# A change to a kernel

A Trainium2 kernel in raw Bass for eight cores. Each change is traced through the code before it is run; then its result is given, and at the end why.

## The reference

~~~python
import math
import jax, jax.numpy as jnp
from jax import lax
import numpy as np
D_MODEL = 1024
BATCH = 8
SEQ = 2048
DEPTH = 2
F32 = jnp.float32
EPS = 1e-6
N_SUB = 3
D_FF = ((8 * D_MODEL // 3 + 127) // 128) * 128
FFN_RES_WEIGHT = 0.5
D_MIX = D_MODEL
POOL_WINDOWS = (2, 4, 8, 16)
N_POOL = len(POOL_WINDOWS)
POOL_WIDTH = D_MIX // 2
POOL_GD = POOL_WIDTH // N_POOL
SGU_WIDTH = D_MIX // 2
SGU_HEADS = 4
SGU_HD = SGU_WIDTH // SGU_HEADS
CHUNK = 128
SSM_WIDTH = D_MIX
SSM_GROUP = 16
SSM_GROUPS = SSM_WIDTH // SSM_GROUP
SSM_STATE = 64
DT_MIN = 1e-3
DT_MAX = 1e-1
N_EVEN = (DEPTH + 1) // 2
N_ODD = DEPTH // 2
kernel_name = 'hybrid_pool_sgu_s5_macaron_adaln'
def rmsnorm(x, g):
    xf = x.astype(F32)
    y = xf * lax.rsqrt(jnp.mean(xf * xf, axis=-1, keepdims=True) + EPS)
    return (y * g.astype(F32)).astype(x.dtype)
def sublayer(x, fn, mod_k, g_pre, g_post, res_weight):
    shift, scale, gate = mod_k[:, 0, None, :], mod_k[:, 1, None, :], mod_k[:, 2, None, :]
    h = rmsnorm(x, g_pre) * (1.0 + scale) + shift
    y = rmsnorm(fn(h), g_post)
    return x + res_weight * gate * y
def swiglu(h, w_in, w_out):
    a, b = jnp.split(h @ w_in, 2, axis=-1)
    return (jax.nn.silu(a) * b) @ w_out
def pool_mixer(a, w_group, ch_scale):
    s_len = a.shape[1]
    cs = jnp.cumsum(a.astype(F32), axis=1)
    pos = jnp.arange(1, s_len + 1, dtype=F32)[None, :, None]
    diffs = []
    for g, w in enumerate(POOL_WINDOWS):
        sl = slice(g * POOL_GD, (g + 1) * POOL_GD)
        c_g = cs[..., sl]
        lagged = jnp.pad(c_g, ((0, 0), (w, 0), (0, 0)))[:, :s_len]
        mean = (c_g - lagged) / jnp.minimum(pos, float(w))
        diffs.append(mean - a[..., sl].astype(F32))
    d = jnp.stack(diffs, axis=2).astype(a.dtype)
    y = jnp.einsum('bsgi,gio->bsgo', d, w_group)
    return y.reshape(a.shape) * ch_scale
def sgu_mixer(z, ln_g, ln_b, w_s, b_s):
    u, v = jnp.split(z, 2, axis=-1)
    bsz, s_len, _ = u.shape
    vf = v.astype(F32).reshape(bsz, s_len, SGU_HEADS, SGU_HD)
    mu = jnp.mean(vf, axis=-1, keepdims=True)
    var = jnp.mean(jnp.square(vf - mu), axis=-1, keepdims=True)
    vn = ((vf - mu) * lax.rsqrt(var + EPS)).reshape(bsz, s_len, SGU_WIDTH) * ln_g + ln_b
    vn = vn.astype(u.dtype).reshape(bsz, s_len // CHUNK, CHUNK, SGU_HEADS, SGU_HD)
    causal = jnp.tril(jnp.ones((CHUNK, CHUNK), dtype=bool))
    w = jnp.where(causal[None], w_s, 0.0)
    s = jnp.einsum('hts,bcshd->bcthd', w, vn) + b_s.T[None, None, :, :, None]
    return u * s.reshape(bsz, s_len, SGU_WIDTH)
def s5_mixer(u, lam_re, lam_im, b_re, b_im, c_re, c_im, d_skip, log_dt, w_glu):
    bsz, s_len, _ = u.shape
    lam = lax.complex(lam_re.astype(F32), lam_im.astype(F32))
    dt = jnp.exp(log_dt.astype(F32))[:, None]
    lam_bar = jnp.exp(lam * dt)
    bmat = lax.complex(b_re.astype(F32), b_im.astype(F32))
    b_bar = ((lam_bar - 1.0) / lam)[..., None] * bmat
    cmat = lax.complex(c_re.astype(F32), c_im.astype(F32))
    uf = u.astype(F32)
    ug = uf.reshape(bsz, s_len, SSM_GROUPS, SSM_GROUP).astype(jnp.complex64)
    bu = jnp.einsum('gpn,bsgn->bsgp', b_bar, ug)
    a_seq = jnp.broadcast_to(lam_bar, (1, s_len) + lam_bar.shape)
    def combine(left, right):
        a_l, x_l = left
        a_r, x_r = right
        return a_r * a_l, a_r * x_l + x_r
    _, states = lax.associative_scan(combine, (a_seq, bu), axis=1)
    y = jnp.einsum('gnp,bsgp->bsgn', cmat, states).real.reshape(bsz, s_len, SSM_WIDTH)
    y = y + d_skip.astype(F32) * uf
    g = jax.nn.gelu(y).astype(u.dtype)
    a, b = jnp.split(g @ w_glu, 2, axis=-1)
    return a * jax.nn.sigmoid(b)
def setup_inputs(seed: int = 0) -> dict:
    key = jax.random.key(seed)
    ks = iter(jax.random.split(key, 32))
    def nrm(shape, scale):
        return jax.random.normal(next(ks), shape, F32) * scale
    D = D_MODEL
    x = nrm((BATCH, SEQ, D), 1.0)
    c = nrm((BATCH, D), 1.0)
    ada_w = nrm((DEPTH, D, N_SUB * 3 * D), 0.5 * D ** -0.5)
    ada_b = nrm((DEPTH, N_SUB * 3 * D), 0.02)
    norm_pre = 1.0 + nrm((DEPTH, N_SUB, D), 0.02)
    norm_post = 1.0 + nrm((DEPTH, N_SUB, D), 0.02)
    ffn_w_in = nrm((DEPTH, 2, D, 2 * D_FF), D ** -0.5)
    ffn_w_out = nrm((DEPTH, 2, D_FF, D), D_FF ** -0.5)
    ab_w_in = nrm((N_EVEN, D, POOL_WIDTH + 2 * SGU_WIDTH), D ** -0.5)
    pool_w = nrm((N_EVEN, N_POOL, POOL_GD, POOL_GD), POOL_GD ** -0.5)
    pool_scale = 1.0 + nrm((N_EVEN, POOL_WIDTH), 0.1)
    sgu_ln_g = 1.0 + nrm((N_EVEN, SGU_WIDTH), 0.02)
    sgu_ln_b = nrm((N_EVEN, SGU_WIDTH), 0.02)
    sgu_w = nrm((N_EVEN, SGU_HEADS, CHUNK, CHUNK), 0.5 * CHUNK ** -0.5)
    sgu_b = 1.0 + nrm((N_EVEN, SGU_HEADS, CHUNK), 0.02)
    ab_w_out = nrm((N_EVEN, POOL_WIDTH + SGU_WIDTH, D), (POOL_WIDTH + SGU_WIDTH) ** -0.5)
    ssm_w_in = nrm((N_ODD, D, SSM_WIDTH), D ** -0.5)
    n_idx = jnp.arange(SSM_STATE, dtype=F32)
    ssm_lam_re = -0.5 + nrm((N_ODD, SSM_GROUPS, SSM_STATE), 0.01)
    ssm_lam_im = jnp.pi * n_idx + nrm((N_ODD, SSM_GROUPS, SSM_STATE), 0.01)
    ssm_b_re = nrm((N_ODD, SSM_GROUPS, SSM_STATE, SSM_GROUP), (2 * SSM_GROUP) ** -0.5)
    ssm_b_im = nrm((N_ODD, SSM_GROUPS, SSM_STATE, SSM_GROUP), (2 * SSM_GROUP) ** -0.5)
    ssm_c_re = nrm((N_ODD, SSM_GROUPS, SSM_GROUP, SSM_STATE), SSM_STATE ** -0.5)
    ssm_c_im = nrm((N_ODD, SSM_GROUPS, SSM_GROUP, SSM_STATE), SSM_STATE ** -0.5)
    ssm_d = nrm((N_ODD, SSM_WIDTH), 1.0)
    ssm_log_dt = jax.random.uniform(next(ks), (N_ODD, SSM_GROUPS), F32,
                                    math.log(DT_MIN), math.log(DT_MAX))
    ssm_w_glu = nrm((N_ODD, SSM_WIDTH, 2 * D), SSM_WIDTH ** -0.5)
    return {'x': x, 'c': c, 'ada_w': ada_w, 'ada_b': ada_b,
            'norm_pre': norm_pre, 'norm_post': norm_post,
            'ffn_w_in': ffn_w_in, 'ffn_w_out': ffn_w_out,
            'ab_w_in': ab_w_in, 'pool_w': pool_w, 'pool_scale': pool_scale,
            'sgu_ln_g': sgu_ln_g, 'sgu_ln_b': sgu_ln_b, 'sgu_w': sgu_w, 'sgu_b': sgu_b,
            'ab_w_out': ab_w_out, 'ssm_w_in': ssm_w_in,
            'ssm_lam_re': ssm_lam_re, 'ssm_lam_im': ssm_lam_im,
            'ssm_b_re': ssm_b_re, 'ssm_b_im': ssm_b_im,
            'ssm_c_re': ssm_c_re, 'ssm_c_im': ssm_c_im,
            'ssm_d': ssm_d, 'ssm_log_dt': ssm_log_dt, 'ssm_w_glu': ssm_w_glu}
def reference(x, c, ada_w, ada_b, norm_pre, norm_post, ffn_w_in, ffn_w_out,
              ab_w_in, pool_w, pool_scale, sgu_ln_g, sgu_ln_b, sgu_w, sgu_b, ab_w_out,
              ssm_w_in, ssm_lam_re, ssm_lam_im, ssm_b_re, ssm_b_im, ssm_c_re, ssm_c_im,
              ssm_d, ssm_log_dt, ssm_w_glu):
    cond = jax.nn.silu(c)
    for l in range(DEPTH):
        mod = (cond @ ada_w[l] + ada_b[l]).reshape(-1, N_SUB, 3, D_MODEL)
        i = l // 2
        x = sublayer(x, lambda h: swiglu(h, ffn_w_in[l, 0], ffn_w_out[l, 0]),
                     mod[:, 0], norm_pre[l, 0], norm_post[l, 0], FFN_RES_WEIGHT)
        if l % 2 == 0:
            def mix(h):
                z = h @ ab_w_in[i]
                y_a = pool_mixer(z[..., :POOL_WIDTH], pool_w[i], pool_scale[i])
                y_b = sgu_mixer(jax.nn.gelu(z[..., POOL_WIDTH:]), sgu_ln_g[i], sgu_ln_b[i],
                                sgu_w[i], sgu_b[i])
                return jnp.concatenate([y_a, y_b], axis=-1) @ ab_w_out[i]
        else:
            def mix(h):
                return s5_mixer(h @ ssm_w_in[i], ssm_lam_re[i], ssm_lam_im[i],
                                ssm_b_re[i], ssm_b_im[i], ssm_c_re[i], ssm_c_im[i],
                                ssm_d[i], ssm_log_dt[i], ssm_w_glu[i])
        x = sublayer(x, mix, mod[:, 1], norm_pre[l, 1], norm_post[l, 1], 1.0)
        x = sublayer(x, lambda h: swiglu(h, ffn_w_in[l, 1], ffn_w_out[l, 1]),
                     mod[:, 2], norm_pre[l, 2], norm_post[l, 2], FFN_RES_WEIGHT)
    return x
~~~

## The kernel

This version passes the check below. Parts that the changes do not touch are left out, as marked.

~~~python
import contextlib
import numpy as np
import concourse.bass as bass
import concourse.mybir as mybir
from concourse.bass_utils import run_bass_kernel_spmd
F32 = mybir.dt.float32
BF16 = mybir.dt.bfloat16
AF = mybir.ActivationFunctionType
ALU = mybir.AluOpType
D = 1024
S = 2048
HS = 1024
DFF = 2816
NM = 22
EPS = 1e-6
ENGS = ("pe", "act", "dve", "pool", "sp")
ORDER = [(0, 0, 0.5), (0, 1, 1.0), (0, 2, 0.5), (1, 0, 0.5), (1, 1, 1.0), (1, 2, 0.5)]
GRAN = 256
SLACK = 700.0
TABLE_SET = {AF.Silu: "silu", AF.Sin: "silu", AF.Ln: "nle", AF.Exp: "nle", AF.Gelu_apprx_tanh: "gelu", AF.Sigmoid: "sig"}
def heap_push(h, item):
    h.append(item)
    i = len(h) - 1
    while i > 0 and h[i] < h[(i - 1) // 2]:
        j = (i - 1) // 2
        h[i], h[j] = h[j], h[i]
        i = j
# ... lines 28 to 43 left out
class View:
    def __init__(self, ap, key, n, space, f32, far=False):
        self.ap, self.key, self.n, self.space, self.f32, self.far = ap, key, n, space, f32, far
class Prog:
    def __init__(self, nc):
        self.nc = nc
        self.ops = []
        self.last_w = {}
        self.readers = {}
        self.chan_last = {}
        self.batch_last = {}
    def granules(self, keys):
        out = []
        for name, lo, hi in keys:
            out.extend((name, g) for g in range(lo // GRAN, (hi + GRAN - 1) // GRAN))
        return out
# ... lines 60 to 93 left out
    def finish_batches(self):
        for o in self.ops:
            extra = set()
            for d in o["deps"]:
                p = self.ops[d]
                if p["chan"] is not None and not (o["chan"] == p["chan"] and o["batch"] == p["batch"]):
                    extra.add(self.batch_last[p["batch"]])
            o["deps"] |= extra
            if o["i"] in o["deps"]:
                raise ValueError("a batch waits for itself")
            if any(d > o["i"] for d in o["deps"]):
                raise ValueError("a batch is split by its reader")
# ... lines 106 to 170 left out
    def emit(self, final_wait_eng="sp"):
# ... lines 172 to 211 left out
        with contextlib.ExitStack() as st:
            esem = {e: st.enter_context(nc.semaphore("s_" + e)) for e in ENGS}
            csem = {c: st.enter_context(nc.semaphore("c_%d" % i)) for i, c in enumerate(total)}
            block = st.enter_context(nc.Block())
            def make(e):
                def body(eng):
                    for o in ops:
                        if o["eng"] != e:
                            continue
                        for key, val in waits[o["i"]]:
                            if key[0] == "chan":
                                eng.wait_ge(csem[key[1]], val)
                            else:
                                eng.wait_ge(esem[key[1]], self.ops[val]["cnt"])
                        inst = o["fn"](eng)
                        if o["chan"] is not None:
# ... lines 228 to 239 left out
class Sb:
    def __init__(self, handle, name, nbytes):
        self.name, self.nbytes = name, nbytes
        self.h = {True: handle, False: handle.bitcast(BF16)}
    def view(self, off, dims, f32, p0, np_):
        sz = 4 if f32 else 2
        if off % sz:
# ... lines 247 to 258 left out
        return View(ap, (self.name, lo * sz * fine, hi * sz * fine), n, "sb", f32, abs(dims[-1][0]) * sz >= 32)
    def f(self, off, dims, p0=0, np_=128):
        return self.view(off, dims, True, p0, np_)
    def b(self, off, dims, p0=0, np_=128):
        return self.view(off, dims, False, p0, np_)
def build():
    nc = bass.Bass("TRN2", target_bir_lowering=False)
    def din(name, shape):
        return nc.dram_tensor(name, list(shape), F32, kind="ExternalInput").ap()
# ... lines 268 to 298 left out
    Ud = [nc.dram_tensor("Ud_scr%d" % p, [8192, 128], BF16, kind="Internal").ap() for p in range(2)]
    Yd = [nc.dram_tensor("Yd_scr%d" % p, [8192, 128], BF16, kind="Internal").ap() for p in range(2)]
    Td = nc.dram_tensor("Td_scr", [128, 8192], BF16, kind="Internal").ap()
    Kd = nc.dram_tensor("Kd_scr", [16, 64 * 240], BF16, kind="Internal").ap()
    Bd = nc.dram_tensor("Bd_scr", [128, 8192], BF16, kind="Internal").ap()
    Cd = nc.dram_tensor("Cd_scr", [128, 8192], BF16, kind="Internal").ap()
    Xs = [nc.dram_tensor("Xs_scr%d" % p, [1024, 1024], F32, kind="Internal").ap() for p in range(2)]
    Ad = nc.dram_tensor("Ad_scr", [128, 672], F32, kind="Internal").ap()
    d_out = nc.dram_tensor("outT", [D, S], F32, kind="ExternalOutput").ap()
    st = contextlib.ExitStack()
    with st:
        def sb(name, nbytes):
            return Sb(st.enter_context(nc.sbuf_tensor(name, [128, nbytes // 4], F32)), name, nbytes)
        NRING = 5
        X = sb("xT_sb", 65536)
        U = sb("Ureg", 45056)
        Y = sb("Yreg", 32768)
        H = [sb("HA", 16384), sb("HB", 16384)]
        RING = sb("ring", NRING * 4096)
        SQ = sb("sqt", 2048)
        RS = sb("rstd", 8192)
        COND = sb("cond", 2048)
        CST = sb("consts", 3840)
        ps_t = st.enter_context(nc.psum_tensor("ps", [128, 4096], F32))
        ps_h = {True: ps_t, False: ps_t.bitcast(BF16)}
        def PS(bank, col=0, dims=((1, 512),), f32=True, p0=0, np_=128):
            w = 4096 if f32 else 8192
            per = w // 8
            ap = bass.AP(ps_h[f32], p0 * w + bank * per + col, [[w, np_]] + [list(d) for d in dims])
            n = 1
            for _, c in dims:
                n *= c
            hi = col + sum(s * (c - 1) for s, c in dims)
            return View(ap, ("ps", bank * GRAN, (bank + hi // per + 1) * GRAN), n, "ps", f32)
        P = Prog(nc)
        def keys(*views):
            return [v.key for v in views if isinstance(v, View)]
        def raw(v):
            return v.ap if isinstance(v, View) else v
        def rw(outs, ins):
            r = keys(*ins)
            return r, keys(*outs) + [k for k in r if k[0] == "ps"]
        def mm(o, l, r, start=True, stop=True, cls=0, after=(), slack=SLACK):
            P.op("pe", lambda e: e.matmul(o.ap, l.ap, r.ap, start=start, stop=stop), reads=keys(l, r), writes=keys(o),
                 cost=max(0.8 * l.n, r.n / 2.4 + 2.2) * (4 if r.f32 else 1), cls=cls, after=after, slack=slack)
        def tr(o, i, ident, cls=-1):
            P.op("pe", lambda e: e.transpose(o.ap, i.ap, ident.ap), reads=keys(i, ident), writes=keys(o), cost=120.0, cls=cls, slack=2500.0)
        def act(o, i, func, bias=0.0, scale=1.0, cls=1, after=()):
            r, w = rw([o], [i, bias, scale])
            c = 186.0 + 0.833 * i.n + (93.0 if isinstance(bias, View) else 0) + (93.0 if isinstance(scale, View) else 0)
            if i.far or o.far:
                c += 0.85 * i.n
            P.op("act", lambda e: e.activation(out=o.ap, in_=i.ap, func=func, bias=raw(bias), scale=raw(scale)),
                 reads=r, writes=w, cost=c, cls=cls, fset=TABLE_SET.get(func), after=after)
        def tt(o, a, b, op, cls=1):
            r, w = rw([o], [a, b])
            P.op("dve", lambda e: e.tensor_tensor(out=o.ap, in0=a.ap, in1=b.ap, op=op), reads=r, writes=w,
                 cost=(a.n * (1.75 if o.far else 1.0) + 151) / 0.96, cls=cls)
        def stt(o, a, s, b, op0, op1, cls=1):
            r, w = rw([o], [a, s, b])
            P.op("dve", lambda e: e.scalar_tensor_tensor(out=o.ap, in0=a.ap, scalar=raw(s), in1=b.ap, op0=op0, op1=op1),
                 reads=r, writes=w, cost=(a.n + 200) / 0.96, cls=cls)
        def ts(o, a, s1, s2, op0, op1=None, cls=1):
            r, w = rw([o], [a, s1, s2])
            if op1 is None:
                fn = lambda e: e.tensor_scalar(out=o.ap, in0=a.ap, scalar1=raw(s1), scalar2=None, op0=op0)
            else:
                fn = lambda e: e.tensor_scalar(out=o.ap, in0=a.ap, scalar1=raw(s1), scalar2=raw(s2), op0=op0, op1=op1)
            P.op("dve", fn, reads=r, writes=w, cost=(a.n / 2 + 151) / 0.96, cls=cls)
        def plus(o, a, b):
            P.op("pool", lambda e: e.tensor_tensor(out=o.ap, in0=a.ap, in1=b.ap, op=ALU.add), reads=keys(a, b), writes=keys(o),
                 cost=250.0 + 2.2 * a.n)
        def cp(o, a, cls=1):
            r, w = rw([o], [a])
            P.op("dve", lambda e: e.tensor_copy(out=o.ap, in_=a.ap), reads=r, writes=w, cost=(a.n / 2 + 151) / 0.96, cls=cls)
        def ms(o, val, cls=1):
            P.op("dve", lambda e: e.memset(o.ap, val), writes=keys(o), cost=(o.n + 100) / 0.96, cls=cls)
        def dma(q, o, i, chan, batch, nbytes, reads=(), writes=(), cls=1, tgt=0.0, after=()):
            P.op(q, lambda e: e.dma_start(out=raw(o), in_=raw(i)), reads=list(reads) + keys(i), writes=list(writes) + keys(o),
                 chan=chan, batch=batch, cost=530.0 if q == "pool" else 400.0, nbytes=nbytes, cls=cls, tgt=tgt, after=after)
        c_off = [0]
        def const(nbytes):
            o = c_off[0]
            c_off[0] += (nbytes + 63) // 64 * 64
            if c_off[0] > CST.nbytes:
                raise ValueError("consts")
            return o
# ... lines 386 to 394 left out
        def own(v, nm, i, n):
            v.key = (nm, i * GRAN, (i + n) * GRAN)
            return v
        def modc(s, i, n=1):
            v = CST.f(o_mod + (s * 24 + i) * 4, [[1, n]])
            return own(v, "mod0", i, n) if s == 0 else v
        def gsc(s, k, n=1):
            v = CST.f(o_gs + (s * 8 + k) * 4, [[1, n]])
            return own(v, "gs0", k, n) if s == 0 else v
        coefc = lambda s, k, n=1: CST.f(o_coef + (s * 8 + k) * 4, [[1, n]])
        x_at = lambda k, t, n=512: X.f((t // HS) * 32768 + k * 4096 + (t % HS) * 4, [[1, n]])
        h_at = lambda p, k, t, n=512: H[p].b(k * 2048 + t * 2, [[1, n]])
        y_at = lambda k, nn, n=512, yb=None: (yb or Y).f(k * 4096 + nn * 2048, [[1, n]])
# ... lines 408 to 410 left out
        def bat():
            batch_n[0] += 1
            return batch_n[0]
        def ring_load(src, n, f32=False, after=()):
            if f32:
                s = NRING - 1
            else:
                s = ring_n[0] % (NRING - 1)
                ring_n[0] += 1
            v = (RING.f if f32 else RING.b)(s * 4096, [[1, n]])
            dma("sp" if f32 else "pool", v, src, ("ring", s, f32), bat(), 128 * n * 4, after=after)
            return s
# ... lines 423 to 427 left out
        def load_x(n, after=()):
            b = bat()
            for k in range(8):
                dma("sp", x_at(k, n * 512), d_x[k * 128:(k + 1) * 128, n * 512:(n + 1) * 512], "x%d" % n, b, 262144, after=after)
        load_x(0)
        act(SQ.b(0, [[1, 1024]], 0, 1), crow, AF.Silu)
        for half in range(2):
            mm(PS(2 + half), CST.b(o_ones, [[1, 128]], 0, 1), SQ.b(half * 1024, [[1, 512]], 0, 1))
            act(COND.b(half * 1024, [[1, 512]]), PS(2 + half), AF.Copy, scale=1024.0)
        def mod_tile(s, mt, slot_view):
            l, sub, _ = ORDER[s]
            o = modc(s, mt)
            P.op("dve", lambda e: e.scalar_tensor_tensor(out=slot_view.ap, in0=slot_view.ap, scalar=1.0, in1=COND.b(0, [[1, 1024]]).ap,
                                                         op0=ALU.mult, op1=ALU.mult, accum_out=o.ap),
                 reads=keys(slot_view, COND.b(0, [[1, 1024]])), writes=keys(slot_view, o), cost=1400.0, cls=0, after=mark[7:8])
        def mod_fin(s, which):
            l, sub, rw_ = ORDER[s]
            ab = lambda lo, n: CST.f(o_adab + (l * 72 + sub * 24 + lo) * 4, [[1, n]])
            np_ = lambda o: CST.f(o + (l * 24 + sub * 8) * 4, [[1, 8]])
            if which == 0:
                tt(modc(s, 0, 16), modc(s, 0, 16), ab(0, 16), ALU.add)
                stt(gsc(s, 0, 8), modc(s, 8, 8), 1.0, np_(o_npre), ALU.add, ALU.mult)
            else:
                tt(modc(s, 16, 8), modc(s, 16, 8), ab(16, 8), ALU.add)
                stt(coefc(s, 0, 8), modc(s, 16, 8), float(rw_), np_(o_npost), ALU.mult, ALU.mult)
# ... lines 453 to 479 left out
        def mod_feed(rate):
            mod_acc[0] += rate
            while mod_queue and (mod_acc[0] >= 1.0 or mod_queue[0][1] in ("a", "b")):
                s_, mt = mod_queue.pop(0)
                if mt == "a":
# ... lines 485 to 487 left out
                else:
                    l, sub, _ = ORDER[s_]
                    slot = ring_load(d_ada[l, sub * 24 + mt], 1024, f32=True)
                    mod_tile(s_, mt, RING.f(slot * 4096, [[1, 1024]]))
                    mod_acc[0] -= 1.0
        def mod_need(s_, part):
            while (s_, part) in mod_queue:
                mod_acc[0] = max(mod_acc[0], 0.0)
                mod_feed(1.0)
        sq_n = [0]
        PRE_CHAIN = ()
        POST_CHAIN = ((5, 0), (0, 0), (0, 1), (2, 0), (2, 1), (3, 0), (3, 1), (5, 1))
        def stat_to(chain, i, acc, n=512):
            if chain and i == 0:
                return acc
            sq_n[0] += 1
            return SQ.b((sq_n[0] % 2) * 1024, [[1, n]])
        def stat(chain, i, bank, acc, q, slack=SLACK, after=()):
            if not chain or i >= 6:
                if chain and i == 6:
                    plus(q, acc, q)
                mm(bank, ones, q, start=(i == (6 if chain else 0)), stop=(i == 7), cls=-1, slack=slack if not chain or slack > SLACK else 4000.0, after=after)
            elif i > 0:
                plus(acc, acc, q)
        ncls = [1]
        def pre_norm(s, p, yb=None):
            mod_need(s, "a")
            for nn in range(2):
                pre_stats(s, p, nn)
            for nn in range(2):
                pre_rstd(nn)
            for nn in range(2):
                pre_h(s, p, nn, yb)
        def pre_stats(s, p, nn, slot=None, after=()):
            chain = (s, p) in PRE_CHAIN
            acc = RS.f(4096, [[1, 512]])
            for k in range(8):
                q = acc if chain and k == 0 else (RS.b(6144 + (k % 2) * 1024, [[1, 512]]) if slot is None else slot(k))
                act(q, x_at(k, p * HS + nn * 512), AF.Square, after=after, cls=ncls[0])
                stat(chain, k, PS(6 + nn), acc, q, after=after)
        def pre_rstd(nn):
            r = RS.f(4096 + nn * 2048, [[1, 512]])
            act(r, PS(6 + nn), AF.Ln, bias=EPS)
            act(r, r, AF.Exp, scale=-0.5, cls=-2)
        def pre_h(s, p, nn, yb=None, share=False):
            r = RS.f(4096 + nn * 2048, [[1, 512]])
            for k in range(8):
                tt(y_at(k, nn, yb=yb), x_at(k, p * HS + nn * 512), r, ALU.mult, cls=ncls[0])
                if share and k % 2:
                    ts(h_at(p, k, nn * 512), y_at(k, nn, yb=yb), gsc(s, k), modc(s, k), ALU.mult, ALU.add, cls=0)
                    continue
                act(h_at(p, k, nn * 512), y_at(k, nn, yb=yb), AF.Identity, bias=modc(s, k), scale=gsc(s, k), cls=ncls[0])
        def post_norm(s, p, perm=False, store=False, yb=None, blocks=((0, 512, 0), (512, 512, 1))):
            mod_need(s, "b")
            r2 = {}
            for t, n, bk in blocks:
                r2[t] = RS.f(t * 4, [[1, n]])
                act(r2[t], PS(4 + bk, 0, [[1, n]]), AF.Ln, bias=EPS)
                act(r2[t], r2[t], AF.Exp, scale=-0.5, cls=-2)
            for t, n, bk in blocks:
                for k in range(8):
                    y = (yb or Y).f(k * 4096 + t * 4, [[1, n]])
                    stt(y, y, coefc(s, k), r2[t], ALU.mult, ALU.mult, cls=ncls[0])
                    if perm:
                        xv = X.f(p * 32768 + k * 4096 + t // 128 * 4, [[1, 4], [8, 128]])
                        tt(xv, xv, (yb or Y).f(k * 4096 + t * 4, [[128, 4], [1, 128]]), ALU.add)
                    else:
                        xv = x_at(k, p * HS + t, n)
                        tt(xv, xv, y, ALU.add, cls=ncls[0])
                    if store:
                        dma("sp", d_out[k * 128:(k + 1) * 128, p * HS + t:p * HS + t + n], xv, ("out", p), 0, 512 * n,
                            writes=[("out", (k * 8 + p * 4 + t // 256) * GRAN, (k * 8 + p * 4 + (t + n) // 256) * GRAN)])
        def half_norm(s, p, s2, p2, nn, yb=None):
            post_norm(s, p, yb=yb, blocks=((nn * 512, 512, nn),))
            pre_stats(s2, p2, nn)
            pre_rstd(nn)
        def evac(bank, j, nn, chain=False, yb=None, on_act=False, sums=None):
            y = y_at(j, nn, yb=yb)
            act(y, PS(bank), AF.Copy, cls=0)
            acc = (sums or RS).f((16384 if sums else 0) + nn * 2048, [[1, 512]])
            q = stat_to(chain, j, acc)
            if on_act:
                act(q, PS(bank), AF.Square, cls=0)
            else:
                tt(q, PS(bank), y, ALU.mult, cls=0)
            stat(chain, j, PS(4 + nn), acc, q)
        last = [None]
        def win(s, p, feed, lo=0, hi=NM):
            l, sub, _ = ORDER[s]
            f = 0 if sub == 0 else 1
            if s == 0 and p == 0 and lo == 0:
                slots = [ring_load(d_win[l, f, m], 2048, after=[ada_dma[(9, 12)[m]] if m < 2 else x1_dma[0]]) for m in range(4)]
                for i, (m, nn) in enumerate(((0, 0), (1, 0), (2, 0), (0, 1), (1, 1), (3, 0), (2, 1), (3, 1))):
                    pa = (i % 2) * 2
                    if i == 2:
                        pre_stats(0, 0, 1, slot=lambda k: U.b(36864 + k * 1024, [[1, 512]]), after=[last[0], mark[1] - 1])
                        pre_rstd(1)
                        pre_h(0, 0, 1)
                    for which, bank in ((0, pa), (1, pa + 1)):
                        for k in range(8):
                            mm(PS(bank), rb(slots[m], k * 256 + which * 128), h_at(p, k, nn * 512), start=(k == 0), stop=(k == 7))
                    last[0] = len(P.ops) - 1
                    act(u_at(m, nn), PS(pa), AF.Silu, cls=0)
                    tt(u_at(m, nn), PS(pa + 1), u_at(m, nn), ALU.mult, cls=0)
                    mark.append(len(P.ops) - 1)
                return
            for m in range(lo, hi):
                slot = ring_load(d_win[l, f, m], 2048)
                for nn in range(2):
                    pa, pb = nn * 2, nn * 2 + 1
                    for which, bank in ((0, pa), (1, pb)):
                        for k in range(8):
                            mm(PS(bank), rb(slot, k * 256 + which * 128), h_at(p, k, nn * 512), start=(k == 0), stop=(k == 7))
                    act(u_at(m, nn), PS(pa), AF.Silu, cls=0)
                    tt(u_at(m, nn), PS(pb), u_at(m, nn), ALU.mult, cls=0)
                mod_feed(feed)
        def wout(s, p, feed, each=None, mid=None, js=range(8), sums=None):
            l, sub, _ = ORDER[s]
            f = 0 if sub == 0 else 1
            for j in js:
                base = (j % 2) * 2
                for half in range(2):
                    slot = ring_load(d_wout[l, f, j, :, half * 1408:(half + 1) * 1408], 1408)
                    for nn in range(2):
                        for kk in range(11):
                            m = half * 11 + kk
                            mm(PS(base + nn), rb(slot, kk * 128), u_at(m, nn), start=(m == 0), stop=(m == NM - 1))
                    if mid is not None and half == 0:
                        mid(j * 2, 2 - base)
                for nn in range(2):
                    evac(base + nn, j, nn, (s, p) in POST_CHAIN, sums=sums)
                if each is not None:
                    each(j, [len(P.ops) - 2])
                if mid is not None:
                    mid(j * 2 + 1, base)
                mod_feed(feed)
        place = lambda i: (H[0], i * 2816) if i < 5 else (X, (i - 5) * 2816)
        def load_last(i, after):
            buf, off = place(i)
            dma("pool", buf.b(off, [[1, 1408]]), d_wout[1, 1, i // 2, :, i % 2 * 1408:(i % 2 + 1) * 1408], ("wl", i), bat(), 720896, after=after)
        def wout_last(s, p):
            cnt = 0
            for t, n, bk in ((0, 512, 0), (512, 256, 1), (768, 256, 2)):
                bk = 4 + bk
                for j in range(8):
                    bank = cnt % 4
                    cnt += 1
                    for m in range(NM):
                        buf, off = place(j * 2 + m // 11)
                        mm(PS(bank, 0, [[1, n]]), buf.b(off + (m % 11) * 256, [[1, 128]]), U.b(m * 2048 + t * 2, [[1, n]]), start=(m == 0), stop=(m == NM - 1))
                    y = Y.f(j * 4096 + t * 4, [[1, n]])
                    act(y, PS(bank, 0, [[1, n]]), AF.Copy, cls=0)
                    acc = RS.f(t * 4, [[1, n]])
                    q = stat_to((s, p) in POST_CHAIN, j, acc, n)
                    tt(q, PS(bank, 0, [[1, n]]), y, ALU.mult, cls=0)
                    if t == 0 and j < 6:
                        load_last(10 + j, [len(P.ops) - 1])
                    stat((s, p) in POST_CHAIN, j, PS(bk, 0, [[1, n]]), acc, q, slack=SLACK + 1.0)
                post_norm(s, p, store=True, blocks=((t, n, bk - 4),))
        PI = float(np.pi)
        def s5_setup():
            b1 = bat()
            so = {}
            off = [0]
            def alloc(nm, nbytes):
                so[nm] = off[0]
                off[0] += (nbytes + 255) // 256 * 256
            for nm in ("lamre", "lamim", "dt", "ar", "ai", "mag", "s2", "sn", "cs", "Lr", "Li", "nr", "den", "qr", "qi", "t0", "t1"):
                alloc(nm, 128)
            alloc("pw", 2304)
# ... lines 658 to 669 left out
            HB = H[1]
# ... lines 671 to 677 left out
            def t_(o, a, b, op):
                tt(o, a, b, op, **ce)
# ... lines 680 to 704 left out
            def cmul(orr, oi, ar_, ai_, br_, bi_, t, o):
                t_(t, ai_, bi_, ALU.mult)
                t_(o, ar_, br_, ALU.mult)
                t_(orr, o, t, ALU.subtract)
                t_(t, ai_, br_, ALU.mult)
                t_(o, ar_, bi_, ALU.mult)
                t_(oi, o, t, ALU.add)
# ... lines 712 to 791 left out
        HA, HB_ = H[0], H[1]
        M_V = [(X, 0), (Y, 0)]
        M_YC = [(X, 16384), (HA, 0)]
        M_W = [(HB_, 0), (U, 32768)]
        M_C = [(HB_, 8192), (U, 40704)]
        M_BN = [(HB_, 12288), (U, 32768 + 6912)]
        def at(m, p, off, dims, f32=False):
            r, o = m[p]
            return (r.f if f32 else r.b)(o + off, dims)
# ... lines 801 to 820 left out
        def mixer0_copy():
            dma("sp", at(M_C, 1, 0, [[1, 1024]], True), at(M_C, 0, 0, [[1, 1024]], True), "m0c", bat(), 524288)
        own_w = {"v": (Y, 16384, d_abv), "p": (X, 8192, d_abp), "u": (Y, 24576, d_abu)}
        pair = [0]
        def mixer0_weights(nm, i):
            r, o, src = own_w[nm]
            dma("pool", r.b(o + i * 4096, [[1, 2048]]), src[i], ("mw", nm, i), bat(), 1048576)
        m_slots = {}
        def weights(p, nm, i, off, n):
            if p == 0:
                r, o, _ = own_w[nm]
                return r.b(o + i * 4096 + off * 2, [[1, n]])
            return rb(m_slots[nm, i], off, n)
        def need(p, nm, i):
            if p == 1 and (nm, i) not in m_slots:
                m_slots[nm, i] = ring_load(own_w[nm][2][i], 2048)
        def abin_v(p, tcs):
            need(p, "v", 0)
            need(p, "v", 1)
            for tc in tcs:
                bank = tc % 4 if p else pair[0] + tc % 2
                for k in range(8):
                    mm(PS(bank), h_at(p, k, tc * 128, 128), weights(p, "v", k // 4, (k % 4) * 512, 512), start=(k == 0), stop=(k == 7))
                act(at(M_V, p, tc * 2048, [[1, 512]], True), PS(bank), AF.Gelu_apprx_tanh, cls=0)
                for hd in range(4):
                    v = at(M_V, p, tc * 2048 + hd * 512, [[1, 128]], True)
                    bn = at(M_BN, p, (tc * 4 + hd) * 24, [[1, 6]], True)
                    P.op("dve", lambda e, v=v, bn=bn: e.bn_stats(out=bn.ap, in_=v.ap), reads=keys(v), writes=keys(bn), cost=292.0)
# ... lines 849 to 865 left out
        def pool_mm(p, g, nn, dst):
            need(p, "p", g // 2)
            bank = (g % 2) * 2 + nn if p else pair[0] + nn
            for k in range(8):
                mm(PS(bank), weights(p, "p", g // 2, k * 256 + (g % 2) * 128, 128), h_at(p, k, nn * 512), start=(k == 0), stop=(k == 7))
            act(dst, PS(bank), AF.Copy, cls=0)
        def pool_out(p, g, nn, cur, a, fix=False):
            w = (2, 4, 8, 16)[g]
            d = lambda n: at(M_W, p, 6912 if p == 0 else 4608, [[1, n]])
            stt(d(512), cur(0, 512), 1.0 / w, a(0, 512), ALU.mult, ALU.subtract, cls=p)
            if fix:
                f = cur(0, w - 1)
                tt(f, f, CST.f(o_inv, [[1, w - 1]]), ALU.mult)
                tt(d(w - 1), f, a(0, w - 1), ALU.subtract)
            mm(PS(6 + nn), poolw(p, g), d(512), cls=-1)
            act(yc(p, g, nn * 512), PS(6 + nn), AF.Identity, scale=pscale(g), cls=0)
# ... lines 882 to 920 left out
        def abin_u(p, gs):
            for g in gs:
                need(p, "u", g // 2)
                for nn in range(2):
                    bank = (g % 2) * 2 + nn if p else pair[0] + nn
                    for k in range(8):
                        mm(PS(bank), weights(p, "u", g // 2, k * 256 + (g % 2) * 128, 128), h_at(p, k, nn * 512), start=(k == 0), stop=(k == 7))
                    act(yc(p, 4 + g, nn * 512), PS(bank), AF.Gelu_apprx_tanh, cls=0)
        def sgu(p, hds=range(4)):
            for hd in hds:
                for nn in range(2):
                    bank = 6 + nn
                    for q in range(4):
                        mm(PS(bank, q * 128, [[1, 128]]), vhat(p, nn * 4 + q, hd), wm(p, hd), cls=-1)
                    stt(PS(bank, 0, [[128, 4], [1, 128]]), PS(bank, 0, [[128, 4], [1, 128]]), lng(hd),
                        at(M_C, p, hd * 512, [[0, 4], [1, 128]], True), ALU.mult, ALU.add, cls=p)
                    o = yc(p, 4 + hd, nn * 512)
                    tt(o, PS(bank), o, ALU.mult, cls=p)
        a_slot = [None]
        def about(p, yb, feed):
            for j in range(8):
                if j % 2 == 0:
# ... lines 943 to 951 left out
                mod_feed(feed)
        def about_sums(yb):
            for nn in range(2):
                for j in range(8):
                    sq_n[0] += 1
                    q = SQ.b((sq_n[0] % 2) * 1024, [[1, 512]])
                    act(q, y_at(j, nn, yb=yb), AF.Square)
                    mm(PS(4 + nn), ones, q, start=(j == 0), stop=(j == 7), cls=-1)
        o_T, o_B, o_C, o_At = 0, 4096, 8192, 12288
        o_tmp, o_xb, o_u8 = 16384, 20480, 24576
        def ssm_in(p):
            R, base, slots = (Y, 0, 8) if p == 0 else (U, 32768, 5)
            uv = Ud[p].rearrange("(m j q) c -> m q j c", j=8, q=128)
            for mt in range(8):
                if mt % 2 == 0:
                    slot = ring_load(d_ssmin[mt // 2], 2048)
                us = base + (mt % slots) * 2048
                for nn in range(2):
                    bank = (mt % 2) * 2 + nn
                    for k in range(8):
                        mm(PS(bank), rb(slot, k * 256 + (mt % 2) * 128), h_at(p, k, nn * 512), start=(k == 0), stop=(k == 7))
                    act(R.b(us + nn * 128, [[128, 8], [1, 64]]), PS(bank, 0, [[1, 8], [8, 64]]), AF.Copy, cls=0)
                dma("sp", uv[mt], R.b(us, [[128, 8], [1, 128]]), ("ud", mt), bat(), 262144,
                    writes=[("Ud%d" % p, mt * GRAN, (mt + 1) * GRAN)])
        spill_b = [None]
        def spill(p, ks=range(8), after=()):
            if ks[0] == 0:
                spill_b[0] = bat()
            b = spill_b[0]
            for k in ks:
                dma("sp", Xs[p][k * 128:(k + 1) * 128, :], X.f(p * 32768 + k * 4096, [[1, 1024]]), "spill", b, 524288, after=after,
                    writes=[("Xs", (p * 8 + k) * GRAN, (p * 8 + k + 1) * GRAN)])
        def reload(p, ks=range(8), after=()):
            for k in ks:
                dma("sp", X.f(p * 32768 + k * 4096, [[1, 1024]]), Xs[p][k * 128:(k + 1) * 128, :], ("rel", k), bat(), 524288, after=after,
                    reads=[("Xs", (p * 8 + k) * GRAN, (p * 8 + k + 1) * GRAN)])
        def s5(p):
            HT = H[p]
# ... lines 990 to 995 left out
            def load(blk):
                dma("sp", X.b(o_u8 + (blk % 2) * 4096, [[1024, 2], [1, 1024]]), uv[:, blk * 2:(blk + 1) * 2, :],
                    ("u8", blk % 2), bat(), 524288, reads=[("Ud%d" % p, blk * 2 * GRAN, (blk + 1) * 2 * GRAN)])
                dma("sp", HT.b(o_B, [[1, 2048]]), Bd[:, blk * 2048:(blk + 1) * 2048], "tb", bat(), 524288, reads=[("Bd", blk * 2 * GRAN, (blk * 2 + 2) * GRAN)])
            def sphase(blk):
                xo = (blk % 2) * 8192
                for pp in range(8):
                    bank = 4 + (pp // 2) % 2
                    for im in range(2):
                        for g2 in range(2):
                            mm(PS(bank, (pp % 2) * 256 + im * 128, [[1, 128]], p0=g2 * 64, np_=64),
                               HT.b(o_B + ((pp * 2 + im) * 128 + g2 * 64) * 2, [[1, 64]]), u8(blk, pp * 2 + g2), cls=-1)
                    if pp % 2 == 1:
                        for q in range(2):
                            act(X.f(xo + (pp - 1 + q) * 4, [[8, 2], [16, 128]]), PS(bank, q * 256, [[128, 2], [1, 128]]), AF.Copy)
            def scan(blk):
                xo = (blk % 2) * 8192
                def aw(lev, w, n):
                    o = o_At + (lev * 96 + w * 32 + blk * 8) * 4
                    if w == 0:
                        return HT.f(o, [[0, n], [0, 2], [1, 8]])
                    return HT.f(o, [[0, n], [32, 2], [1, 8]])
                def step(lev, dst, src, srcs, n):
                    t1 = X.f(o_tmp, [[16, n], [8, 2], [1, 8]])
                    t2 = X.f(o_tmp + 2048, [[16, n], [8, 2], [1, 8]])
                    tt(t1, aw(lev, 0, n), src, ALU.mult, cls=2)
                    tt(t2, aw(lev, 1, n), srcs, ALU.mult, cls=2)
                    f = lambda o: X.f(o, [[1, 16 * n]])
                    tt(f(o_tmp), f(o_tmp), f(o_tmp + 2048), ALU.add, cls=2)
                    tt(dst, dst, t1, ALU.add, cls=2)
                xs = lambda c, st_, n: X.f(xo + c * 64, [[16 * st_, n], [8, 2], [1, 8]])
                xw = lambda c, st_, n: X.f(xo + c * 64 + 32, [[16 * st_, n], [-8, 2], [1, 8]])
                def level(lev, dst, src, n):
                    d2 = 2 << lev
                    for lo in range(0, n, 32):
                        c = min(32, n - lo)
                        step(lev, xs(dst + lo * d2, d2, c), xs(src + lo * d2, d2, c), xw(src + lo * d2, d2, c), c)
# ... lines 1033 to 1046 left out
            def yphase(blk):
# ... lines 1048 to 1052 left out
                for q in range(2):
                    for i in range(4):
                        for g2 in range(2):
                            gl = (q * 4 + i) * 2 + g2
                            o = PS(7 - g2 - 2 * (top and q), i * 128, [[1, 128]])
                            p0 = g2 * 64
                            mm(o, HT.b(o_T + gl * 256, [[1, 128]]), u8(blk, gl), start=True, stop=False, cls=-1, slack=late)
                            for im in range(2):
                                mm(o, HT.b(o_C + (gl // 2) * 512 + im * 256, [[1, 128]], p0, 64), X.b(o_xb + (gl // 2) * 512 + im * 256, [[1, 128]], p0, 64),
                                   start=False, stop=(im == 1), cls=-1, slack=late)
                    for g2 in range(2):
                        act(X.b(ys + (q * 8 + g2) * 256, [[256, 4], [1, 128]]), PS(7 - g2 - 2 * (top and q)), AF.Gelu_apprx_tanh)
                    if top:
                        dma("sp", yv[:, blk * 2 + q, :], X.b(ys + q * 2048, [[1, 1024]]), ("yl", q), bat(), 262144,
                            writes=[("Yd%d" % p, (blk * 2 + q) * GRAN, (blk * 2 + q + 1) * GRAN)])
                        y_end[0] = len(P.ops) - 1
                if top:
                    return
                dma("sp", yv[:, blk * 2:(blk + 1) * 2, :], X.b(ys, [[1024, 2], [1, 1024]]), ("yd", blk % 2), bat(), 524288,
                    writes=[("Yd%d" % p, blk * 2 * GRAN, (blk * 2 + 2) * GRAN)])
            load(0)
            sphase(0)
            for blk in range(4):
                if blk < 3:
                    load(blk + 1)
                    sphase(blk + 1)
                scan(blk)
                yphase(blk)
        y_end = [0]
        def load_g(p):
            gv = Yd[p].rearrange("(m j q) c -> m q j c", j=8, q=128)
            for k in range(8):
                dma("sp", H[0].b(k * 2048, [[128, 8], [1, 128]]), gv[k], ("g", k), bat(), 262144,
                    reads=[("Yd%d" % p, k * GRAN, (k + 1) * GRAN)])
                P.ops[-1]["order"].add(y_end[0])
        def glu(yb, each=None, chain=False):
            for j2 in range(8):
                slot = ring_load(d_glu[j2], 2048)
                for nn in range(2):
                    pa, pb = nn * 2, nn * 2 + 1
                    for which, bank in ((0, pa), (1, pb)):
                        for k in range(8):
                            mm(PS(bank), rb(slot, k * 256 + which * 128), H[0].b(k * 2048 + nn * 1024, [[1, 512]]), start=(k == 0), stop=(k == 7))
                    y = y_at(j2, nn, yb=yb)
                    act(y, PS(pb), AF.Sigmoid, cls=0)
                    tt(y, PS(pa), y, ALU.mult, cls=0)
                    acc = RS.f(nn * 2048, [[1, 512]])
                    q = stat_to(chain, j2, acc)
                    act(q, y, AF.Square, cls=0)
                    if each is not None and nn == 1:
                        each(j2, [len(P.ops) - 1])
                    stat(chain, j2, PS(4 + nn), acc, q)
        pre_stats(0, 0, 0)
        pre_rstd(0)
        pre_h(0, 0, 0)
        win(0, 0, 0.5, 0, 4)
        s5_setup()
        load_x(2, [mark[2]])
        load_x(3, [mark[4]])
        pre_norm(0, 1)
        win(0, 0, 0.6, 4, NM)
        wout(0, 0, 1.0)
        post_norm(0, 0)
        pre_norm(1, 0)
        for m in range(NM):
            win(0, 1, 1.0 if m < 5 else 0.25, m, m + 1)
            if 8 <= m < 16:
                spill(0, [m - 8], [len(P.ops) - 1])
            if m in (12, 14):
                mixer0_weights("v", m // 2 - 6)
            if m in (17, 19):
                mixer0_weights("u", (m - 17) // 2)
        mixer0_prep()
# ... lines 1126 to 1131 left out
        def mid(i, base):
            pair[0] = base
            between[i]()
        wout(0, 1, 1.5, mid=mid)
        mixer0_copy()
        ncls[0] = 0
        mod_need(1, "a")
        for nn in range(2):
            half_norm(0, 1, 1, 1, nn)
            pre_h(1, 1, nn)
        ncls[0] = 1
        reload(0, range(4))
        about(0, U, 1.0)
# ... lines 1145 to 1148 left out
        for nn in range(2):
            half_norm(1, 0, 2, 0, nn, yb=U)
        abin_u(1, range(4))
        for g in range(4):
            for nn in range(2):
                pool_mm(1, g, nn, Y.f(16384 + g * 4096 + nn * 2048, [[1, 512]]))
        H.reverse()
        pre_h(2, 0, 0, yb=U, share=True)
        pre_h(2, 0, 1, yb=U)
        v_norm(1)
        for m in range(NM):
# ... lines 1160 to 1163 left out
            if m == 10:
                about(1, None, 0.0)
                post_norm(1, 1)
                pre_norm(2, 1)
        wout(2, 0, 0.6)
        win(2, 1, 1.0)
        post_norm(2, 0)
        pre_norm(3, 0)
        wout(2, 1, 0.6)
        win(3, 0, 1.0)
        post_norm(2, 1)
        pre_norm(3, 1)
        wout(3, 0, 0.6)
        post_norm(3, 0)
        pre_norm(4, 0)
        for m in range(9):
            win(3, 1, 0.0, m, m + 1)
            if m < 8:
                spill(0, [m], [len(P.ops) - 1])
            mod_feed(1.0)
        ssm_in(0)
        s5(0)
        win(3, 1, 1.0, 9, NM)
        wout(3, 1, 0.0)
        post_norm(3, 1)
        pre_norm(4, 1)
        load_g(0)
        glu(U, lambda j, a: reload(0, [j], a))
        ssm_in(1)
        post_norm(4, 0, perm=True, yb=U)
        spill(0)
        pre_norm(5, 0)
        s5(1)
        win(5, 0, 1.0)
        wout(5, 0, 0.0, js=range(1), sums=RING)
        load_g(1)
        glu(X, chain=True)
        post_norm(4, 1, perm=True, yb=X)
        pre_norm(5, 1, yb=X)
        wout(5, 0, 0.0, lambda j, a: reload(0, [0, 1] if j == 1 else [j], a), js=range(1, 8), sums=RING)
        post_norm(5, 0, store=True)
        for m in range(NM):
            win(5, 1, 0.0, m, m + 1)
            if m % 2 == 0 and m >= 2:
                load_last((m - 2) // 2, [len(P.ops) - 1])
        wout_last(5, 1)
        P.finish_batches()
        P.schedule()
        P.emit()
    return nc
def prep_shared(inp):
    f = np.float32
    out = {}
    aw = np.asarray(inp["ada_w"], f)
    out["ada_r"] = np.ascontiguousarray(aw.reshape(2, 1024, 72, 128).transpose(0, 2, 3, 1))
    out["adab_r"] = np.ascontiguousarray(np.asarray(inp["ada_b"], f).reshape(2, 72, 128).transpose(2, 0, 1))
    out["npre_r"] = np.ascontiguousarray(np.asarray(inp["norm_pre"], f).reshape(2, 3, 8, 128).transpose(3, 0, 1, 2))
    out["npost_r"] = np.ascontiguousarray(np.asarray(inp["norm_post"], f).reshape(2, 3, 8, 128).transpose(3, 0, 1, 2))
    wi = np.asarray(inp["ffn_w_in"], f)
    wi = wi.reshape(2, 2, 8, 128, 2, NM, 128)
    out["win_r"] = np.ascontiguousarray(wi.transpose(0, 1, 5, 3, 2, 4, 6)).reshape(2, 2, NM, 128, 2048)
    wo = np.asarray(inp["ffn_w_out"], f).reshape(2, 2, NM, 128, 8, 128)
    out["wout_r"] = np.ascontiguousarray(wo.transpose(0, 1, 4, 3, 2, 5)).reshape(2, 2, 8, 128, NM * 128)
    ab = np.ascontiguousarray(np.asarray(inp["ab_w_in"], f)[0].reshape(8, 128, 6, 256).transpose(2, 1, 0, 3)).reshape(6, 128, 2048)
    out["abp_r"] = np.ascontiguousarray(ab[0:2])
# ... lines 1229 to 1258 left out
_NC_CACHE = {}
def kernel(**inp):
    if 0 not in _NC_CACHE:
        _NC_CACHE[0] = build()
    nc = _NC_CACHE[0]
# ... lines 1264 to 1276 left out
~~~

## The check

Each version is built for the chip and then run in the instruction-level simulator with its race detector on. The run must end, and the outputs must be finite and agree with the reference within bounds. A version can fail by a data race, a semaphore race, a deadlock, NaN or inf, wrong values, a read of memory that it has not written, or a refusal by the build. The simulator fills memory that was never written with NaN and refuses most reads of bytes that still belong to an earlier tile. The race detector takes semaphore waits and drains, with what follows from them, as order. Queue order serves between TensorE's matmuls and transposes, except in the row-tile case below; on another engine it does not order a compute instruction's write after an earlier compute instruction's read, whatever the distance. It also counts as data races, when nothing orders them, two engines on one PSUM bank and 32-partition quadrant, reads included; two matmuls from different row tiles of one tiling mode into one bank and quadrant; and two Pool instructions in which different Q7 cores both read or both write the same 16 partitions, the cores being counted from each operand's start partition. A wait on an engine's compute instruction covers its earlier compute instructions. Most reads of SBUF or PSUM bytes last written under another tensor's name are refused, padding included.

## Change 1, to the kernel above

~~~diff
--- before.py
+++ after.py
@@ -537,28 +537,28 @@
                     ts(h_at(p, k, nn * 512), y_at(k, nn, yb=yb), gsc(s, k), modc(s, k), ALU.mult, ALU.add, cls=0)
                     continue
                 act(h_at(p, k, nn * 512), y_at(k, nn, yb=yb), AF.Identity, bias=modc(s, k), scale=gsc(s, k), cls=ncls[0])
-        def post_norm(s, p, perm=False, store=False, yb=None, blocks=((0, 512, 0), (512, 512, 1))):
+        def post_norm(s, p, streams=None, store=False, yb=None, blocks=((0, 512, 0), (512, 512, 1))):
             mod_need(s, "b")
             r2 = {}
+            if streams:
+                for bk in range(2):
+                    act(tokens(RS, 0, bk), PS(4 + bk, 0, [[128, 4], [1, 128]]), AF.Ln, bias=EPS)
             for t, n, bk in blocks:
                 r2[t] = RS.f(t * 4, [[1, n]])
-                act(r2[t], PS(4 + bk, 0, [[1, n]]), AF.Ln, bias=EPS)
+                if streams is None:
+                    act(r2[t], PS(4 + bk, 0, [[1, n]]), AF.Ln, bias=EPS)
                 act(r2[t], r2[t], AF.Exp, scale=-0.5, cls=-2)
             for t, n, bk in blocks:
                 for k in range(8):
                     y = (yb or Y).f(k * 4096 + t * 4, [[1, n]])
                     stt(y, y, coefc(s, k), r2[t], ALU.mult, ALU.mult, cls=ncls[0])
-                    if perm:
-                        xv = X.f(p * 32768 + k * 4096 + t // 128 * 4, [[1, 4], [8, 128]])
-                        tt(xv, xv, (yb or Y).f(k * 4096 + t * 4, [[128, 4], [1, 128]]), ALU.add)
-                    else:
-                        xv = x_at(k, p * HS + t, n)
-                        tt(xv, xv, y, ALU.add, cls=ncls[0])
+                    xv = x_at(k, p * HS + t, n)
+                    tt(xv, xv, y, ALU.add, cls=ncls[0])
                     if store:
                         dma("sp", d_out[k * 128:(k + 1) * 128, p * HS + t:p * HS + t + n], xv, ("out", p), 0, 512 * n,
                             writes=[("out", (k * 8 + p * 4 + t // 256) * GRAN, (k * 8 + p * 4 + (t + n) // 256) * GRAN)])
-        def half_norm(s, p, s2, p2, nn, yb=None):
-            post_norm(s, p, yb=yb, blocks=((nn * 512, 512, nn),))
+        def half_norm(s, p, s2, p2, nn, yb=None, streams=None):
+            post_norm(s, p, yb=yb, streams=streams, blocks=((nn * 512, 512, nn),))
             pre_stats(s2, p2, nn)
             pre_rstd(nn)
         def evac(bank, j, nn, chain=False, yb=None, on_act=False, sums=None):
@@ -1085,6 +1085,10 @@
                 dma("sp", H[0].b(k * 2048, [[128, 8], [1, 128]]), gv[k], ("g", k), bat(), 262144,
                     reads=[("Yd%d" % p, k * GRAN, (k + 1) * GRAN)])
                 P.ops[-1]["order"].add(y_end[0])
+        def tokens(buf, off, nn):
+            v = buf.f(off + nn * 16, [[1, 4], [8, 128]])
+            v.key = (v.key[0], off, off + 4096)
+            return v
         def glu(yb, each=None, chain=False):
             for j2 in range(8):
                 slot = ring_load(d_glu[j2], 2048)
@@ -1093,9 +1097,10 @@
                     for which, bank in ((0, pa), (1, pb)):
                         for k in range(8):
                             mm(PS(bank), rb(slot, k * 256 + which * 128), H[0].b(k * 2048 + nn * 1024, [[1, 512]]), start=(k == 0), stop=(k == 7))
-                    y = y_at(j2, nn, yb=yb)
-                    act(y, PS(pb), AF.Sigmoid, cls=0)
-                    tt(y, PS(pa), y, ALU.mult, cls=0)
+                    gate = RS.f(4096 + nn * 2048, [[128, 4], [1, 128]])
+                    act(RS.f(4096 + nn * 2048, [[1, 512]]), PS(pb), AF.Sigmoid, cls=0)
+                    y = tokens(yb, j2 * 4096, nn)
+                    tt(y, PS(pa, 0, [[128, 4], [1, 128]]), gate, ALU.mult, cls=0)
                     acc = RS.f(nn * 2048, [[1, 512]])
                     q = stat_to(chain, j2, acc)
                     act(q, y, AF.Square, cls=0)
@@ -1190,15 +1195,16 @@
         load_g(0)
         glu(U, lambda j, a: reload(0, [j], a))
         ssm_in(1)
-        post_norm(4, 0, perm=True, yb=U)
+        for nn in range(2):
+            half_norm(4, 0, 5, 0, nn, yb=U, streams=nn == 0)
+            pre_h(5, 0, nn)
         spill(0)
-        pre_norm(5, 0)
         s5(1)
         win(5, 0, 1.0)
         wout(5, 0, 0.0, js=range(1), sums=RING)
         load_g(1)
         glu(X, chain=True)
-        post_norm(4, 1, perm=True, yb=X)
+        post_norm(4, 1, streams=True, yb=X)
         pre_norm(5, 1, yb=X)
         wout(5, 0, 0.0, lambda j, a: reload(0, [0, 1] if j == 1 else [j], a), js=range(1, 8), sums=RING)
         post_norm(5, 0, store=True)
~~~

### Trace

1. Hunks in order.
   - `post_norm`: `perm` becomes `streams`. When true, two Ln activations read banks 4 and 5 and write all of RS[0,4096) through `tokens`. The X add is always contiguous.
   - `half_norm`: passes `streams` on.
   - `tokens`: new view `[[1,4],[8,128]]` at `off + nn*16`, key widened to `(name, off, off+4096)`.
   - `glu`: Sigmoid goes to RS[4096+nn*2048, +2048). The product goes to `tokens(yb, j2*4096, nn)`. The Square reads that view.
   - Main sequence: `post_norm(4,0,perm)` and `pre_norm(5,0)` become two `half_norm` plus `pre_h` trips before `spill(0)`. `post_norm(4,1)` gets `streams=True`.

2. Is the permutation the same? Before, y element t+a*128+b was added to X element t//128+a+8b, so t=512 started at element 4. Now element (a,b) of `PS(pa, 0, [[128,4],[1,128]])` goes to nn*4+a+8b, since nn*16 bytes is 4 floats. For nn=0, (0,0) goes to 0 and (3,127) to 1019. For nn=1, (0,0) goes to 4 and (3,127) to 1023. The two halves tile 0..1023 exactly and stay inside the 4096-byte row. y is now in token order, so the plain `tt(xv, xv, y, ...)` with `x_at` is right.

3. Are the statistics aligned? `act(q, y, AF.Square)` reads (a,b) in order and writes q[a*128+b], so q and banks 4 and 5 stay in stream order. Then `act(tokens(RS, 0, bk), PS(4 + bk, 0, [[128, 4], [1, 128]]), AF.Ln)` scatters bank column a*128+b to token bk*4+a+8b, the same map. After both trips RS[0,4096) is in token order. Exp on `RS.f(t*4, [[1, n]])` and the stt both use tokens t..t+511. Aligned.

4. Shapes. `q` is [128,512] while `y` is [128,4,128]. An activation with unequal dims but equal count already runs in `act(X.b(ys + ..., [[256, 4], [1, 128]]), PS(...))`, whose input is flat 512. On VectorE, the changed `tt` has y, the PSUM operand and `gate` all as 4x128. Only one tensor input is PSUM, which meets the Trainium skill's PSUM page (a second PSUM input would read as zeros). The output is fp32 SBUF. All operands start at partition 0, so no quadrant mismatch arises.

5. Keys. The nn=0 write of y touches elements 0..3 of every 8, and nn=1 touches 4..7. The widened key makes the nn=1 tt wait for the nn=0 tt and its Square, which is conservative and acyclic. A later stt on `k*4096 + t*4` falls inside that key and finds the nn=1 write, which is itself ordered after the nn=0 one. For RS, the bk=0 Ln claims [0,4096), so it waits for readers of both chain accumulators at RS 0 and 2048, including `plus(q, acc, q)` at i=6.
   The key arithmetic in `view` is partly left out: `lo * sz * fine`. If `fine` were not 1 for U, X and RS, the byte key here would miss. The printed lines do not settle that, so a residue remains.

6. Does `gate` collide? RS is 8192 bytes and the gates take [4096,6144) and [6144,8192). Other users there are the `pre_stats` scratch at 6144 and 7168 and the `pre_rstd` results. Before `glu(U)`, `pre_norm(4, 1)` has ended in program order. Before `glu(X)`, the norm of (5,0) has ended too. The chain accumulators are at 0 and 2048. Trips j2=0 and j2=1 reuse the same gate bytes. The Sigmoid write on ScalarE conflicts by key with the earlier tt read on VectorE, so it gets a dependency.

7. `half_norm(4, 0, 5, 0, nn, yb=U, streams=nn == 0)`.
   - nn=0: streams is True, both Lns run, Exp covers RS[0,2048), and tokens 0..511 are updated. Then `pre_stats(5,0,0)` uses scratch 6144 and 7168 and bank 6, `pre_rstd(0)` writes 4096..6144, and `pre_h` writes Y and H[0].
   - nn=1: streams is False. Would the second half lose its Ln, or get it twice? `if streams:` is skipped, and `if streams is None:` is also false. Only Exp runs on RS[2048,4096), which holds the Ln from the first trip. Nothing in the nn=0 trip writes below 4096, since `PRE_CHAIN` is empty. Exactly one Ln and one Exp per element.
   - `pre_rstd(1)` overwrites 6144..8192 after its own scratch has been consumed by the matmuls. The bank 7 Ln read follows those matmuls.

8. Removed with `pre_norm(5, 0)`: its `mod_need(s, "a")`. `pre_h(5,0,nn)` reads `modc(5,k)` and `gsc(5,k)`, and `half_norm` only calls `mod_need(4, "b")`. Are those columns traced earlier? The queue's construction is left out. `pre_h(0,0,0)` runs at the start with no need call, so 16 tiles of step 0 are already made. In the usual step order, 8+4*24+16=120 tiles remain up to (5,"a").
   Printed feeds:
   - 18*0.6=10.8
   - wout(0,0) 8, total 18.8
   - win(0,1) 5+4.25=9.25, total 28.05
   - wout(0,1) 12, total 40.05
   - about(0) 8, total 48.05
   - wout(2,0) 4.8, total 52.85
   - win(2,1) 22, total 74.85
   - wout(2,1) 4.8, total 79.65
   - win(3,0) 22, total 101.65
   - wout(3,0) 4.8, total 106.45
   - nine feeds of 1.0, total 115.45
   - win(3,1) from 9 on, 13, total 128.45

   The left-out feed of win(2,0) and the `mod_need` boosts can only add. 128.45 exceeds 120, and also the 128 of the whole queue. After the 16th tile the head item "a" is popped at once by `mod_queue[0][1] in ("a", "b")`. So the columns are written before `pre_h` in program order, barring a queue order or an `mod_acc` start that is not printed.

9. Moved work against `spill(0)`. `pre_h` reads X and writes Y and H[0]. H[0]'s last readers are the matmuls of `glu(U)`. `ssm_in(1)` reads H[1] and stages in U from 32768, above the y rows ending at 32768. `spill(0)` still follows every post_norm write of X, and `s5(1)` overwrites X only after the spill and `pre_h` reads by key. No DMA enters another batch, so the two raises in `finish_batches` get no new trigger.

10. `glu(X, chain=True)`. The y rows are X[0,32768), the spilled half, used after `s5(1)` ends. `tokens(X, ...)` starts at `j2*4096` and stays in its row. `post_norm(4, 1, streams=True, yb=X)` writes `x_at(k, 1024+t)` at 32768 and above, which is separate. Partial sums of `wout(5,0)` live in RING at 16384, not in RS, and its j=0 trip issues no matmul into banks 4 and 5, because `stat` with i=0 and a chain does nothing. The name `tokens` is bound before any call with a true `streams`.

11. PSUM. Sigmoid reads pb and the tt reads pa, as before. The two Lns read banks 4 and 5 once each, with both banks listed as written through `rw`, so later `s5(1)` matmuls are ordered after them. `schedule` and `emit` are left out in part, and no new kind of dependency is handed to them.

12. Weighing. No fault was found. The riskiest new access is the read of `modc(5,k)` without `mod_need(5, "a")`, closed by the feed total of 128.45 against 120. Next is the hand-made key of `tokens`, closed by the byte-and-granule form except for the unseen `fine`. The data map agrees at both ends for nn=0 and nn=1. The forecast is that the version passes.

Verdict before the run: it passes the check (chance of passing: 88 in 100).

### Result

The version passed the check.

## Why change 1 passed

A near version gave wrong values:

~~~text
output 0 (8, 2048, 1024): relative error 2.338e-01 (under 2e-2 is asked for); farthest at (7, 787, 401): 2.248502731323242 for -5.867779731750488
~~~

From that version to this one:

~~~diff
--- before.py
+++ after.py
@@ -548,6 +548,5 @@
                 if streams is None:
                     act(r2[t], PS(4 + bk, 0, [[1, n]]), AF.Ln, bias=EPS)
-                if streams is not False:
-                    act(r2[t], r2[t], AF.Exp, scale=-0.5, cls=-2)
+                act(r2[t], r2[t], AF.Exp, scale=-0.5, cls=-2)
             for t, n, bk in blocks:
                 for k in range(8):
~~~

The easiest place to break is the three-valued `streams` in `half_norm(4, 0, 5, 0, nn, yb=U, streams=nn == 0)`. At nn=0, `if streams:` runs both Lns and fills RS[0,4096) in token order. The Exp then covers only `r2[0]`, which is RS[0,2048). At nn=1, `streams` is False, so neither `if streams:` nor `if streams is None:` issues an Ln. RS[2048,4096) still holds the logarithm from the first trip and must get its Exp there. The unconditional `act(r2[t], r2[t], AF.Exp, scale=-0.5, cls=-2)` gives it exactly one.

The near version guarded that line with `if streams is not False:`. The only call that passes False is this nn=1 trip, so the stt for tokens 512 to 1023 of sublayer (4,0) multiplied by ln(mean square + EPS) instead of its inverse square root. That is finite and wrong, which matches the relative error of 2.338e-01. The farthest element, token 787, lies in that half. Every other call has None or True and keeps its Exp.

The deciding rule comes from the code: each rstd element needs one Ln and one Exp before the stt reads it.

On a chip. No chip run of this version is shown, and a pass in the simulator leaves that open.

The trace in hindsight. Step 7 decided it: it followed False through both tests and counted one Ln and one Exp per element. One phrase there is false: "Nothing in the nn=0 trip writes below 4096". The two Lns write RS[0,4096) and the Exp writes RS[0,2048). What holds is that nothing after the Lns in that trip writes RS[2048,4096). The feed sum of 128.45 in step 8 recounts correctly. It rests on the left-out queue construction and on `about` and `mod_feed`, both partly left out. Step 5 left `fine` in `view` open. The pass shows no unordered access through these keys in the simulator, but not the value of `fine`.

To carry over. When a shared helper gains a flag with None, True and False, and one call does work for a later call, follow each value through every branch and count the stages each half receives before its first reader.
